# Shortening the end of the output-projection routine: where the second half's gained rows are kept, and how the final rows leave the chip

A Trainium2 kernel in Tile, reviewed for correctness before it was run.

## The reference

~~~python
import jax, jax.numpy as jnp
from jax import lax
import numpy as np
D_MODEL = 1024
BATCH = 1
SEQ = 512
DEPTH = 4
N_MIXERS = 3
GRID_W = 64
D_FF = -(-8 * D_MODEL // (3 * 256)) * 256
NORM_EPS = 1e-6
NEG_INF = -1e30
QBLK = 128
A_GROUPS = ((128, 1), (512, 4), (2048, 16))
A_NG = len(A_GROUPS)
A_HEAD_DIM = 64
A_HEADS = D_MODEL // A_HEAD_DIM
A_QKV = 3 * A_NG * A_HEADS * A_HEAD_DIM
B_HEAD_DIM = 128
B_HEADS = D_MODEL // B_HEAD_DIM
B_KV_HEADS = 2
B_ROPE_THETA = 10000.0
B_QKV = (B_HEADS + 2 * B_KV_HEADS) * B_HEAD_DIM
C_HEADS = 16
C_Q_LORA = 384
C_KV_LORA = 256
C_NOPE = 64
C_ROPE = 32
C_V = 64
C_ROPE_THETA = 10000.0
C_IN = C_Q_LORA + C_KV_LORA + C_ROPE
N_A = (DEPTH + 2) // 3
N_B = (DEPTH + 1) // 3
N_C = DEPTH // 3
kernel_name = 'hybrid_dilated_axial_mla_encoder'
def rms_norm(x, gain):
    xf = x.astype(jnp.float32)
    y = xf * lax.rsqrt(jnp.mean(xf * xf, axis=-1, keepdims=True) + NORM_EPS)
    return (y * gain.astype(jnp.float32)).astype(x.dtype)
def rope(x, pos, theta):
    dim = x.shape[-1]
    half = dim // 2
    freqs = jnp.power(jnp.float32(theta), -jnp.arange(half, dtype=jnp.float32) * 2.0 / dim)
    ang = pos[:, None] * freqs[None, :]
    cos = jnp.cos(ang)[:, None, :]
    sin = jnp.sin(ang)[:, None, :]
    x1 = x[..., :half].astype(jnp.float32)
    x2 = x[..., half:].astype(jnp.float32)
    return jnp.concatenate([x1 * cos - x2 * sin, x1 * sin + x2 * cos], axis=-1).astype(x.dtype)
def axial_rope(x, row, col, theta):
    half = x.shape[-1] // 2
    return jnp.concatenate([rope(x[..., :half], row, theta), rope(x[..., half:], col, theta)], axis=-1)
def alibi_slopes(n):
    return jnp.asarray(2.0 ** (-8.0 * np.arange(1, n + 1) / n), dtype=jnp.float32)
def dense_block_attention(q, k, v):
    B, S, KVH, G, dq = q.shape
    nblk = S // QBLK
    qb = q.reshape(B, nblk, QBLK, KVH, G, dq).transpose(1, 0, 2, 3, 4, 5)
    scale = dq ** -0.5
    def attend(qi):
        s = jnp.einsum('bqkgd,bskd->bkgqs', qi, k).astype(jnp.float32) * scale
        p = jax.nn.softmax(s, axis=-1)
        return jnp.einsum('bkgqs,bske->bqkge', p.astype(v.dtype), v)
    o = lax.map(attend, qb)
    return o.transpose(1, 0, 2, 3, 4, 5).reshape(B, S, -1)
def dilated_window_attention(q, k, v, window, dilation, slopes):
    B, S, H, dh = q.shape
    d = dilation
    radius = window // (2 * dilation)
    wb = radius
    L = S // d
    nb = -(-L // wb)
    Lp = nb * wb
    def by_residue(a):
        return a.reshape(B, L, d, H, dh).transpose(0, 2, 1, 3, 4)
    qb = jnp.pad(by_residue(q), ((0, 0), (0, 0), (0, Lp - L), (0, 0), (0, 0))).reshape(B, d, nb, wb, H, dh)
    def key_blocks(a):
        ap = jnp.pad(by_residue(a), ((0, 0), (0, 0), (wb, Lp - L + wb), (0, 0), (0, 0)))
        ap = ap.reshape(B, d, nb + 2, wb, H, dh)
        return jnp.concatenate([ap[:, :, :-2], ap[:, :, 1:-1], ap[:, :, 2:]], axis=3)
    kb = key_blocks(k)
    vb = key_blocks(v)
    s = jnp.einsum('bdnqhe,bdnche->bdnhqc', qb, kb).astype(jnp.float32) * (dh ** -0.5)
    a_idx = jnp.arange(wb)
    c_idx = jnp.arange(3 * wb)
    diff = c_idx[None, :] - wb - a_idx[:, None]
    j_idx = (jnp.arange(nb) * wb)[:, None] - wb + c_idx[None, :]
    valid = (jnp.abs(diff) <= radius)[None] & ((j_idx >= 0) & (j_idx < L))[:, None, :]
    dist = (jnp.abs(diff) * d).astype(jnp.float32)
    bias = -slopes[:, None, None] * dist[None]
    s = s + bias[None, None, None]
    s = jnp.where(valid[None, None, :, None], s, NEG_INF)
    lse = jax.nn.logsumexp(s, axis=-1)
    p = jnp.exp(s - lse[..., None])
    o = jnp.einsum('bdnhqc,bdnche->bdnqhe', p.astype(vb.dtype), vb)
    o = o.reshape(B, d, Lp, H, dh)[:, :, :L].transpose(0, 2, 1, 3, 4).reshape(B, S, H, dh)
    lse = lse.transpose(0, 1, 2, 4, 3).reshape(B, d, Lp, H)[:, :, :L].transpose(0, 2, 1, 3).reshape(B, S, H)
    return o, lse
def mixer_a(x, wqkv, wo):
    B, S, _ = x.shape
    qkv = (x @ wqkv).reshape(B, S, 3, A_NG, A_HEADS, A_HEAD_DIM)
    slopes = alibi_slopes(A_NG * A_HEADS).reshape(A_NG, A_HEADS)
    outs = []
    lses = []
    for g, (window, dilation) in enumerate(A_GROUPS):
        o, l = dilated_window_attention(qkv[:, :, 0, g], qkv[:, :, 1, g], qkv[:, :, 2, g], window, dilation, slopes[g])
        outs.append(o)
        lses.append(l)
    wgt = jax.nn.softmax(jnp.stack(lses, axis=0), axis=0)
    o = jnp.sum(wgt[..., None] * jnp.stack(outs, axis=0).astype(jnp.float32), axis=0)
    return o.reshape(B, S, -1).astype(x.dtype) @ wo
def mixer_b(x, wqkv, qnorm, knorm, wo):
    B, S, _ = x.shape
    qkv = x @ wqkv
    nq = B_HEADS * B_HEAD_DIM
    nk = B_KV_HEADS * B_HEAD_DIM
    q = qkv[..., :nq].reshape(B, S, B_HEADS, B_HEAD_DIM)
    k = qkv[..., nq:nq + nk].reshape(B, S, B_KV_HEADS, B_HEAD_DIM)
    v = qkv[..., nq + nk:].reshape(B, S, B_KV_HEADS, B_HEAD_DIM)
    q = rms_norm(q, qnorm)
    k = rms_norm(k, knorm)
    rows = S // GRID_W
    row = jnp.repeat(jnp.arange(rows, dtype=jnp.float32), GRID_W)
    col = jnp.tile(jnp.arange(GRID_W, dtype=jnp.float32), rows)
    q = axial_rope(q, row, col, B_ROPE_THETA)
    k = axial_rope(k, row, col, B_ROPE_THETA)
    q = q.reshape(B, S, B_KV_HEADS, B_HEADS // B_KV_HEADS, B_HEAD_DIM)
    return dense_block_attention(q, k, v) @ wo
def mixer_c(x, win, qnorm, kvnorm, wuq, wukv, wo):
    B, S, _ = x.shape
    c = x @ win
    cq = c[..., :C_Q_LORA]
    ckv = c[..., C_Q_LORA:C_Q_LORA + C_KV_LORA]
    kr = c[..., C_Q_LORA + C_KV_LORA:]
    q = (rms_norm(cq, qnorm) @ wuq).reshape(B, S, C_HEADS, C_NOPE + C_ROPE)
    kv = (rms_norm(ckv, kvnorm) @ wukv).reshape(B, S, C_HEADS, C_NOPE + C_V)
    pos = jnp.arange(S, dtype=jnp.float32)
    q = jnp.concatenate([q[..., :C_NOPE], rope(q[..., C_NOPE:], pos, C_ROPE_THETA)], axis=-1)
    kr = rope(kr[:, :, None, :], pos, C_ROPE_THETA)
    k = jnp.concatenate([kv[..., :C_NOPE], jnp.broadcast_to(kr, (B, S, C_HEADS, C_ROPE))], axis=-1)
    v = kv[..., C_NOPE:]
    return dense_block_attention(q[:, :, :, None, :], k, v) @ wo
def swiglu(x, wg, wu, wd):
    return (jax.nn.silu(x @ wg) * (x @ wu)) @ wd
def setup_inputs(seed: int = 0) -> dict:
    key = jax.random.key(seed)
    ks = jax.random.split(key, 20)
    f32 = jnp.float32
    def w(k, shape, fan_in):
        return jax.random.normal(k, shape, f32) * (fan_in ** -0.5)
    def g(k, shape):
        return 1.0 + 0.05 * jax.random.normal(k, shape, f32)
    return {
        'x': jax.random.normal(ks[0], (BATCH, SEQ, D_MODEL), f32),
        'norm_mix_pre': g(ks[1], (DEPTH, D_MODEL)),
        'norm_mix_post': g(ks[2], (DEPTH, D_MODEL)),
        'norm_ffn_pre': g(ks[3], (DEPTH, D_MODEL)),
        'norm_ffn_post': g(ks[4], (DEPTH, D_MODEL)),
        'ffn_wg': w(ks[5], (DEPTH, D_MODEL, D_FF), D_MODEL),
        'ffn_wu': w(ks[6], (DEPTH, D_MODEL, D_FF), D_MODEL),
        'ffn_wd': w(ks[7], (DEPTH, D_FF, D_MODEL), D_FF),
        'a_wqkv': w(ks[8], (N_A, D_MODEL, A_QKV), D_MODEL),
        'a_wo': w(ks[9], (N_A, A_HEADS * A_HEAD_DIM, D_MODEL), A_HEADS * A_HEAD_DIM),
        'b_wqkv': w(ks[10], (N_B, D_MODEL, B_QKV), D_MODEL),
        'b_qnorm': g(ks[11], (N_B, B_HEAD_DIM)),
        'b_knorm': g(ks[12], (N_B, B_HEAD_DIM)),
        'b_wo': w(ks[13], (N_B, B_HEADS * B_HEAD_DIM, D_MODEL), B_HEADS * B_HEAD_DIM),
        'c_win': w(ks[14], (N_C, D_MODEL, C_IN), D_MODEL),
        'c_qnorm': g(ks[15], (N_C, C_Q_LORA)),
        'c_kvnorm': g(ks[16], (N_C, C_KV_LORA)),
        'c_wuq': w(ks[17], (N_C, C_Q_LORA, C_HEADS * (C_NOPE + C_ROPE)), C_Q_LORA),
        'c_wukv': w(ks[18], (N_C, C_KV_LORA, C_HEADS * (C_NOPE + C_V)), C_KV_LORA),
        'c_wo': w(ks[19], (N_C, C_HEADS * C_V, D_MODEL), C_HEADS * C_V),
    }
def reference(x, norm_mix_pre, norm_mix_post, norm_ffn_pre, norm_ffn_post, ffn_wg, ffn_wu, ffn_wd,
              a_wqkv, a_wo, b_wqkv, b_qnorm, b_knorm, b_wo,
              c_win, c_qnorm, c_kvnorm, c_wuq, c_wukv, c_wo):
    h = x
    for i in range(DEPTH):
        kind = i % N_MIXERS
        j = i // N_MIXERS
        y = rms_norm(h, norm_mix_pre[i])
        if kind == 0:
            y = mixer_a(y, a_wqkv[j], a_wo[j])
        elif kind == 1:
            y = mixer_b(y, b_wqkv[j], b_qnorm[j], b_knorm[j], b_wo[j])
        else:
            y = mixer_c(y, c_win[j], c_qnorm[j], c_kvnorm[j], c_wuq[j], c_wukv[j], c_wo[j])
        h = h + rms_norm(y, norm_mix_post[i])
        y = swiglu(rms_norm(h, norm_ffn_pre[i]), ffn_wg[i], ffn_wu[i], ffn_wd[i])
        h = h + rms_norm(y, norm_ffn_post[i])
    return h
_drawn_inputs = setup_inputs
def setup_inputs(seed=0):
    import zlib
    import numpy as np
    out = dict(_drawn_inputs(seed))
    spreads = {}
    factors = {'b_knorm': 2.848, 'c_qnorm': 8.0}
    for name, (base, spread) in spreads.items():
        noise = np.random.default_rng([zlib.crc32(name.encode()), seed]).standard_normal(out[name].shape)
        drawn = base * np.exp(spread * noise) if base else spread * noise
        out[name] = __import__('jax').numpy.asarray(drawn.astype(out[name].dtype))
    for name, factor in factors.items():
        out[name] = (out[name] * factor).astype(out[name].dtype)
    return out
~~~

## The kernel before

This version passed the check below.

Parts that the change does not touch are left out, as marked.

~~~python
import math
from contextlib import ExitStack
import numpy as np
import concourse.bass as bass
import concourse.tile as tile
from concourse import mybir
from concourse.masks import make_identity
F32 = mybir.dt.float32
F32R = mybir.dt.float32r
AF = mybir.ActivationFunctionType
ALU = mybir.AluOpType
AX = mybir.AxisListType
P = 128
S = 512
D = 1024
NB = S // P
KD = D // P
DFF = 2816
NF = DFF // P
EPS = 1e-6
BIG = 1e34
A_HEADS = 16
A_NG = 3
B_HEADS = 8
C_HEADS = 16
# ... lines 26 to 28 left out
def const_tables():
# ... lines 30 to 41 left out
    def angles(pos, dim):
        half = dim // 2
        fr = np.power(f(10000.0), -np.arange(half, dtype=f) * f(2.0) / f(dim)).astype(f)
        return (pos.astype(f)[:, None] * fr[None, :]).astype(f)
    t = np.arange(S)
# ... lines 47 to 87 left out
class Net:
    def __init__(self, ctx, tc, a):
        self.tc, self.nc, self.a = tc, tc.nc, a
        nc = self.nc
        pool = lambda name, bufs, **k: ctx.enter_context(tc.tile_pool(name=name, bufs=bufs, **k))
# ... lines 93 to 96 left out
        pool("pad", 1).tile([P, 56], F32, name="pad")
        self.ps = pool("ps", 2, space=bass.MemoryType.PSUM)
        self.ident = self.base.tile([P, P], F32, name="ident")
        make_identity(nc, self.ident)
        self.mhalf = self.base.tile([P, 32], F32, name="mhalf")
        nc.vector.memset(self.mhalf, -0.5)
        self.h = [self.base.tile([P, D], F32, name=f"h{t}") for t in range(NB)]
        self.yh = self.base.tile([P, KD, S + 64], F32R, name="yh")
        self.yl = self.base.tile([P, KD, S + 64], F32R, name="yl")
# ... lines 106 to 109 left out
    def bank(self, tag):
        return self.ps.tile([P, 512], F32, tag=tag, name=self.uid("ps" + tag))
    def split(self, hi, lo, src, eng=None):
        nc = self.nc
        x = nc.scalar.activation(hi, src, AF.Copy)
        y = (eng or nc.vector).tensor_tensor(lo, src, hi.bitcast(F32), op=ALU.subtract)
        return x, y
    def behind(self, *ins):
# ... lines 118 to 121 left out
    def wtiles(self, pool=None, bufs=2):
        raw = self.wp.tile([P, 1024], F32, tag="raw", name=self.uid("raw"), bufs=3)
        if pool is None:
            hi = self.wp.tile([P, 1024], F32R, tag="whi", name=self.uid("whi"))
            lo = self.wp.tile([P, 1024], F32R, tag="wlo", name=self.uid("wlo"))
        else:
            hi, lo = [pool.tile([P, 1024], F32R, tag=f"wx{i}", name=self.uid("wx"), bufs=bufs) for i in range(2)]
        return raw, hi, lo
    def wload(self, src, shape, pool=None, bufs=2):
# ... lines 131 to 133 left out
        view = lambda x: x[:, :n].rearrange(
            f"p ({' '.join(names)}) -> p {' '.join(names)}", **dict(zip(names, shape)))
        self.nc.sync.dma_start(out=view(raw), in_=src)
        for c in (slice(0, n // 2), slice(n // 2, n)):
            self.split(hi[:, c], lo[:, c], raw[:, c])
        return view(hi), view(lo)
    def mm3(self, out, sh, sl, mh, ml, start, stop):
        nc = self.nc
        nc.tensor.matmul(out, sh, mh, start=start, stop=False)
        nc.tensor.matmul(out, sh, ml, start=False, stop=False)
        nc.tensor.matmul(out, sl, mh, start=False, stop=stop)
    def gain(self, row, pool, tag, eng=None):
        g = pool.tile([P, D], F32, tag=tag, name=self.uid("gain"), bufs=1)
        (eng or self.nc.gpsimd).dma_start(out=g, in_=row.partition_broadcast(P))
        return g
    def rstd(self, ss, n, count):
        nc = self.nc
        v = self.small.tile([P, 8], F32, tag="var", name=self.uid("var"))
        nc.vector.tensor_scalar(v[:, :n], ss, 1.0 / count, EPS, op0=ALU.mult, op1=ALU.add)
        r = self.small.tile([P, 8], F32, tag="rstd", name=self.uid("rstd"))
        nc.gpsimd.tensor_tensor(r[:, :n], v[:, :n], self.mhalf[:, :n], op=ALU.pow)
        return r
    def pre_norm(self, t, gain, fast=False):
        nc = self.nc
        yn = self.work.tile([P, D], F32, tag="yn", name=self.uid("yn"))
        hv = [slice(0, 512), slice(512, D)]
        ss = []
        for c in hv:
            ss.append(self.small.tile([P, 1], F32, tag="ss", name=self.uid("ss")))
            junk = self.work.tile([P, 512], F32, tag="junk", name=self.uid("junk"), bufs=1)
            nc.scalar.activation(junk, self.h[t][:, c], AF.Square, accum_out=ss[-1])
            if not fast:
                nc.gpsimd.tensor_tensor(yn[:, c], self.h[t][:, c], gain[:, c], op=ALU.mult)
        v = self.small.tile([P, 1], F32, tag="v0", name=self.uid("v0"))
        nc.vector.tensor_scalar(v, ss[0], 1.0 / D, EPS, op0=ALU.mult, op1=ALU.add)
        r = self.rstd2(ss[1], v)
        if fast:
            for c in hv:
                nc.vector.scalar_tensor_tensor(yn[:, c], self.h[t][:, c], r, gain[:, c], op0=ALU.mult, op1=ALU.mult)
        else:
            nc.scalar.activation(yn[:, hv[0]], yn[:, hv[0]], AF.Copy, scale=r)
            nc.gpsimd.tensor_scalar(yn[:, hv[1]], yn[:, hv[1]], r, 1.0, op0=ALU.mult, op1=ALU.mult)
        return yn
    def rstd2(self, ss, v0):
        nc = self.nc
        v = self.small.tile([P, 1], F32, tag="v1", name=self.uid("v1"))
        nc.vector.scalar_tensor_tensor(v, ss, 1.0 / D, v0, op0=ALU.mult, op1=ALU.add)
        r = self.small.tile([P, 1], F32, tag="r1", name=self.uid("r1"))
        nc.gpsimd.tensor_tensor(r, v, self.mhalf[:, 0:1], op=ALU.pow)
        return r
    def norm_t(self, t, yn, wrap):
        for i, tag in enumerate(("p", "o")):
            pt = self.bank(tag)
            for k in range(4):
                self.nc.tensor.transpose(pt[:, k * P:(k + 1) * P], yn[:, (4 * i + k) * P:(4 * i + k + 1) * P],
                                         self.ident)
            src = pt.rearrange("p (k t) -> p k t", k=4)
            ks = slice(4 * i, 4 * i + 4)
            ts = slice(t * P, (t + 1) * P)
            self.split(self.yh[:, ks, ts], self.yl[:, ks, ts], src)
            if wrap and t == 0:
                self.nc.scalar.activation(self.yh[:, ks, S:S + 64], self.yh[:, ks, 0:64].bitcast(F32), AF.Copy)
                self.nc.scalar.activation(self.yl[:, ks, S:S + 64], self.yl[:, ks, 0:64].bitcast(F32), AF.Copy)
    def rest(self, n=1):
        for _ in range(min(n, len(self.loads))):
            self.loads.pop(0)()
    def flush(self, n=NB):
        for _ in range(min(n, len(self.pending))):
            self.pending.pop(0)()
    def rows_out(self, yp, stat, nf, w, acc_in, final, late=None, R=5):
        nc = self.nc
        npair = nf // 2
        v0 = {}
        yt = {}
        gains = {}
        def load_gains():
            gains["post"] = self.gain(final[0], yp, "gpost")
            if final[1] is not None:
                gains["pre"] = self.gain(final[1], yp, "gpre")
        if final is not None and late is None:
            load_gains()
        def evac(t, half, bank):
            if t not in yt:
                yt[t] = acc_in[t] if acc_in else yp.tile([P, D], F32, tag=f"y{t}", name=self.uid("y"), bufs=1)
            hc = slice(half * 512, (half + 1) * 512)
            y = yt[t][:, hc]
            if final is None:
                if t % 2:
                    nc.vector.tensor_copy(y, bank)
                else:
                    nc.scalar.activation(y, bank, AF.Copy)
                return
            src = bank
            if acc_in:
                nc.vector.tensor_tensor(y, bank, y, op=ALU.add)
                src = y
            ss = self.small.tile([P, 1], F32, tag="ss", name=self.uid("ss"))
            junk = self.work.tile([P, 512], F32, tag="junk", name=self.uid("junk"), bufs=1)
            nc.scalar.activation(junk, src, AF.Square, accum_out=ss)
            nc.vector.tensor_tensor(y, src, gains["post"][:, hc], op=ALU.mult)
            if half == 0:
                v = self.small.tile([P, 1], F32, tag="vh", name=self.uid("vh"))
                nc.vector.tensor_scalar(v, ss, 1.0 / D, EPS, op0=ALU.mult, op1=ALU.add)
                v0[t] = v
                return
            r = self.rstd2(ss, v0[t])
            for c in (slice(0, 512), slice(512, D)):
                nc.vector.scalar_tensor_tensor(self.h[t][:, c], yt[t][:, c], r, self.h[t][:, c],
                                               op0=ALU.mult, op1=ALU.add)
        def one(bank, f, t, wt):
            sh, sl = stat(f)
            tb = slice(t * P, (t + 1) * P)
            self.mm3(bank, sh[:, tb], sl[:, tb], wt[0][:, f % 2, :], wt[1][:, f % 2, :], f == 0, f == nf - 1)
        def load(half, pr, pool=None):
            return self.wload(w[pr * 256:(pr + 1) * 256, half * 512:(half + 1) * 512]
                              .rearrange("(j p) c -> p j c", p=P), (2, 512), pool)
        ws, banks = {}, {}
        if late is None:
            banks = {t: self.bank("aass"[t]) for t in range(NB)}
            for pr in range(npair):
                wt = load(0, pr)
                for t in range(NB):
                    for f in (2 * pr, 2 * pr + 1):
                        one(banks[t], f, t, wt)
                    yield 1.3
        else:
            for tg in ((0, 1), (2, 3)):
                for t in tg:
                    banks[t] = self.bank("aass"[t])
                for f in range(nf - 1):
                    if f // 2 not in ws:
                        ws[f // 2] = load(0, f // 2)
                    for t in tg:
                        one(banks[t], f, t, ws[f // 2])
                    yield 1.3
            late()
            load_gains()
            for t in range(NB):
                one(banks[t], nf - 1, t, ws[npair - 1])
                yield 0.65
        for t in range(NB):
            evac(t, 0, banks[t])
        banks = {t: self.bank("popo"[t]) for t in range(NB)}
        R = min(R, npair)
        cut = npair - R if final is not None else npair
        for pr in range(cut):
            wt = load(1, pr)
            for t in range(NB):
                for f in (2 * pr, 2 * pr + 1):
                    one(banks[t], f, t, wt)
                yield 1.3
        if final is None:
            for t in range(NB):
                evac(t, 1, banks[t])
            return
        ws = {pr: load(1, pr, yp if pr < npair - 3 else None) for pr in range(cut, npair)}
        self.pending = []
        for t in range(NB):
            for pr in range(cut, npair):
                if pr == npair - 2 and t >= 2:
                    self.flush(1)
                for f in (2 * pr, 2 * pr + 1):
                    one(banks[t], f, t, ws[pr])
                yield 1.3
            evac(t, 1, banks[t])
            if "pre" not in gains:
                nc.sync.dma_start(out=self.a["out"][t * P:(t + 1) * P, :], in_=self.h[t])
            else:
                self.pending.append(lambda t=t, yn=self.pre_norm(t, gains["pre"], t > 1 and final[3]): self.norm_t(t, yn, final[2]))
    def ffn(self, i, final):
        nc, tc = self.nc, self.tc
        wg, wu, wd = self.a["ffn_wg"][i], self.a["ffn_wu"][i], self.a["ffn_wd"][i]
        with ExitStack() as es:
            hp = es.enter_context(tc.tile_pool(name=self.uid("hp"), bufs=13, reuse_waits="tile"))
            yp = es.enter_context(tc.tile_pool(name=self.uid("yp"), bufs=1, reuse_waits="tile"))
            hT = {}
            def gate_up(fp):
                wt = {}
                def load(m):
                    w = (wg, wu)[m]
                    wt[m] = [self.wload(w[kk * 512:(kk + 1) * 512, fp * 256:(fp + 1) * 256]
                                        .rearrange("(k p) f -> p k f", p=P), (4, 256)) for kk in range(2)]
                def mm(m, j, ms, t3=False):
                    for k in range(KD):
                        if t3 and k == 4:
                            self.flush(1)
                        wh, wl = wt[m][k // 4]
                        self.mm3(bk[m][j][:, ms], wh[:, k % 4, j * P:(j + 1) * P], wl[:, k % 4, j * P:(j + 1) * P],
                                 self.yh[:, k, ms], self.yl[:, k, ms], k == 0, k == KD - 1)
                bk = [[self.bank(t) for t in ("a", "s")], [self.bank(t) for t in ("p", "o")]]
                if fp == 0:
                    self.flush(len(self.pending) - 2)
                    load(0)
                    mm(0, 0, slice(0, 256))
                    mm(0, 1, slice(0, 256))
                    load(1)
                    mm(1, 0, slice(0, 256))
                    self.flush(1)
                    mm(1, 1, slice(0, 256), True)
                    for m in range(2):
                        for j in range(2):
                            mm(m, j, slice(256, 512))
                else:
                    for m in range(2):
                        load(m)
                        for j in range(2):
                            mm(m, j, slice(0, 512))
                for j in range(2):
                    f = 2 * fp + j
                    sg = yp.tile([P, 512], F32, tag="sg", name=self.uid("sg"), bufs=2)
                    nc.scalar.activation(sg, bk[0][j], AF.Silu)
                    nc.vector.tensor_tensor(sg, sg, bk[1][j], op=ALU.mult)
                    ht = hp.tile([P, 2, 512], F32R, tag="hT", name=self.uid("hT"))
                    self.split(ht[:, 0, :], ht[:, 1, :], sg)
                    hT[f] = ht
            c1 = 12
            stat = lambda c: lambda f: (hT[c + f][:, 0, :], hT[c + f][:, 1, :])
            for fp in range(c1 // 2):
                gate_up(fp)
            acc = [yp.tile([P, D], F32, tag=f"y{t}", name=self.uid("y")) for t in range(NB)]
            for _ in self.rows_out(yp, stat(0), c1, wd[:c1 * P, :], acc, None):
                pass
            for fp in range(c1 // 2, NF // 2):
                gate_up(fp)
            for _ in self.rows_out(yp, stat(c1), NF - c1, wd[c1 * P:, :], acc, final):
                pass
    def mixer_a(self, j, final):
        nc, tc = self.nc, self.tc
        w = self.a["a_wqkv"][j]
        yh, yl = self.yh, self.yl
        eo = ExitStack()
        op = eo.enter_context(tc.tile_pool(name=self.uid("aot"), bufs=7, reuse_waits="tile"))
        es = eo.enter_context(ExitStack())
        ap = es.enter_context(tc.tile_pool(name=self.uid("aat"), bufs=1, reuse_waits="tile"))
        dist = ap.tile([P, 512], F32, name=self.uid("dist"))
        kd = [[ap.tile([P, NB, 2, P], F32R, name=self.uid("kd")) for _ in range(2)] for _ in range(2)]
        pT = [ap.tile([P, 2, 512], F32R, name=self.uid("pT")) for _ in range(2)]
        st, oT, ot = {}, {}, {}
        done = set()
        self.odone = set()
        self.unit = -1
        new = lambda tag, shape, dt=F32R, bufs=1: ap.tile(shape, dt, tag=tag, name=self.uid(tag), bufs=bufs)
        def wait(n):
            while self.unit < n:
                yield "wait"
        def vproj(wt, dst):
            for cp in range(2):
                bk = self.bank("a")
                for ci in range(2):
                    tb = slice(64 + (2 * cp + ci) * P, 192 + (2 * cp + ci) * P)
                    for k in range(KD):
                        wh, wl = wt[k // 4]
                        self.mm3(bk[:, ci * 256:(ci + 1) * 256], yh[:, k, tb], yl[:, k, tb],
                                 wh[:, k % 4, :], wl[:, k % 4, :], k == 0, k == KD - 1)
                        if k % 2:
                            yield 0.65
                dst(cp, bk)
        def proj_v0(u):
            c0 = 2 * 3072 + u * 256
            wt = [self.wload(w[kk * 512:(kk + 1) * 512, c0:c0 + 256]
                             .rearrange("(k p) f -> p k f", p=P), (4, 256)) for kk in range(2)]
# ... lines 395 to 399 left out
            yield from gated(vproj(wt, dst), 8, 16 * u - 2)
            done.add(("v0", u))
        def proj_v12(p):
            vt = {}
# ... lines 404 to 411 left out
            for g in (1, 2):
# ... lines 413 to 420 left out
                vt[g] = self.work.tile([P, D], F32, tag="yn", name=self.uid("vt"))[:, :S]
# ... lines 422 to 424 left out
            def rest(tag="a"):
                turn(2, tag)
                done.add(("v12", p))
            st["turn"] = rest
        def gated(gen, n, unit):
# ... lines 430 to 441 left out
        def lo_scaled(out, src, hi):
            nc.vector.scalar_tensor_tensor(out, src, -0.125, hi.bitcast(F32), op0=ALU.mult, op1=ALU.subtract)
        def qk_evac(bk, g, s):
            for hh in range(2):
# ... lines 446 to 482 left out
        def filler():
            yield from proj_v0(0)
            yield from proj_v12(0)
            for p in range(1, 8):
                yield from after(proj_qk(p, 0, 0, 8 * p - 5))
                yield from proj_qk(p, 0, 1, 8 * p - 5)
                done.add(("x", p))
                if p % 2 == 0:
                    yield from proj_v0(p // 2)
                for g in (1, 2):
                    for s in range(2):
                        yield from proj_qk(p, g, s, 8 * p - 1)
                done.add(("yz", p))
                yield from proj_v12(p)
        def scores(p, hh, bp):
            hd = 2 * p + hh
            if hh == 0 and bp == 0:
                st["xs", p] = ap.tile([P, NB, 4], F32, tag="xs", name=self.uid("xs"), bufs=2)
                st["ml", p] = ap.tile([P, 2, 2, NB], F32, tag="ml", name=self.uid("ml"), bufs=2)
            xs, ml = st["xs", p], st["ml", p]
            if bp % 2 == 0:
                bias = st["bias"] = new("bias", [P, 256], F32, 2)
                parts = ((slice(0, 256), 0),) if bp == 0 else ((slice(0, 128), 1), (slice(128, 256), 2))
                for c, g in parts:
                    nc.gpsimd.tensor_scalar(bias[:, c], dist[:, (256 if bp else 0):][:, c], _slope(g, hd), 1.0,
                                            op0=ALU.mult, op1=ALU.mult)
            bias = st["bias"]
            sp = self.bank("s")
# ... lines 511 to 534 left out
            for pb, s_, bi, m, l in todo:
                nc.vector.tensor_tensor_reduce(out=pb, in0=s_, in1=bi, scale=1.0, scalar=3.0e38,
                                               op0=ALU.add, op1=ALU.min, accum_out=m)
            for pb, s_, bi, m, l in todo:
                nc.scalar.activation(pb, pb, AF.Exp, bias=m, scale=-1.0, accum_out=l)
            st["p", p, hh, bp] = pp
            if hh == 1 and bp == 3:
# ... lines 542 to 545 left out
                xn = ap.tile([P, NB, 4], F32, tag="xn", name=self.uid("xn"), bufs=2)
# ... lines 547 to 560 left out
        def values(p, hh, bp):
# ... lines 562 to 564 left out
            if bp == 1:
# ... lines 566 to 578 left out
                if hh == 0:
                    oT[p] = op.tile([P, S], F32, tag="ot", name=self.uid("ot"))
                nc.scalar.activation(oT[p][rows], out[64:], AF.Copy)
                nc.vector.tensor_tensor(oT[p][rows], out[:64], oT[p][rows], op=ALU.add)
                return
            if bp == 2:
# ... lines 585 to 599 left out
        def weigh(p):
# ... lines 601 to 603 left out
            sm = lambda s, sh: self.small.tile(sh, F32, tag=s, name=self.uid(s), bufs=2)
# ... lines 605 to 611 left out
            tt = sm("tt", [P, 2, 2, NB])
            nc.vector.tensor_tensor(tt[:, 0], dd[:, :, 0], ml[:, 1], op=ALU.mult)
            nc.vector.tensor_tensor(tt[:, 1], dd[:, :, 1], lx, op=ALU.mult)
            nc.vector.tensor_tensor(mm, tt[:, 0], tt[:, 1], op=ALU.add)
            nc.vector.reciprocal(mm, mm)
            nc.vector.tensor_tensor(dd, dd, mm.unsqueeze(2).to_broadcast([P, 2, 2, NB]), op=ALU.mult)
            st["dd", p] = dd
        def spread(p):
# ... lines 620 to 622 left out
            wr = self.small.tile([16, P], F32, tag="wr", name=self.uid("wr"), bufs=1)
# ... lines 624 to 645 left out
        def combine(p):
# ... lines 647 to 649 left out
            with self.behind(*st["last"]):
                (nc.gpsimd if p < 7 else nc.vector).tensor_tensor(x, x, wb[1], op=ALU.mult)
                nc.vector.tensor_tensor(o, o, wb[0], op=ALU.mult)
            nc.vector.tensor_tensor(o, o, x, op=ALU.add)
        def out_split(p):
            if p < 2:
                ot[p] = [op.tile([P, S], F32R, tag=f"os{p}{i}", name=self.uid("os"), bufs=1) for i in range(2)]
            else:
                ot[p] = yh[:, p, :S], yl[:, p, :S]
            with self.behind(*st["last"]):
                self.split(*ot[p], oT[p])
            self.odone.add(p)
        def ready(f):
            while len(self.odone) < min(f + 3, 7):
# ... lines 664 to 667 left out
        for n, (g, s) in enumerate(((0, 0), (0, 1), (1, 0), (1, 1))):
# ... lines 669 to 671 left out
            for k in range(KD):
                qk_mm(banks[g, s], wts[g, s], slice(0, 256), k)
                if (n, k) in ((2, 3), (3, 7)):
                    self.flush(1)
        nc.sync.dma_start(out=dist, in_=self.a["t_dist"])
        for hh in range(2):
            for x in kd[hh]:
# ... lines 679 to 745 left out
    def dense(self, ap, heads, get, M, G, before, each, end, lt=3, lv=5):
# ... lines 747 to 749 left out
        def scores(h, b):
# ... lines 751 to 754 left out
            m = self.small.tile([P, 1], F32, tag="m", name=self.uid("m"))
            nc.vector.tensor_reduce(m, sp, axis=AX.X, op=ALU.min)
            x = ap.tile([P, S], F32, tag="pr", name=self.uid("pr"), bufs=4 if G == 1 else 3)
            l = self.small.tile([P, 1], F32, tag="l", name=self.uid("l"))
            nc.scalar.activation(x, sp, AF.Exp, bias=m, scale=-1.0, accum_out=l)
            r = self.small.tile([P, 1], F32, tag="r", name=self.uid("r"))
            nc.vector.reciprocal(r, l)
            nc.gpsimd.tensor_scalar(x, x, r, 1.0, op0=ALU.mult, op1=ALU.mult)
            pr[h, b] = x
        def transposes(h, b):
# ... lines 765 to 769 left out
            if i == 0:
                pt[h, b // G] = [ap.tile([P, NB, G * P], F32R, tag=f"pt{n}", name=self.uid("pt"), bufs=4 if G == 1 else 3)
# ... lines 772 to 775 left out
        def values(h, b):
# ... lines 777 to 793 left out
            if b == NB - 1:
                o = ob.pop(h)
                if M < P:
                    x = ap.tile([M, S], F32, tag="os", name=self.uid("os"), bufs=1)
                    nc.scalar.activation(x, o[M:], AF.Copy)
                    nc.vector.tensor_tensor(x, o[:M], x, op=ALU.add)
                    o = x
                self.split(dst[0], dst[1], o)
                self.odone.add(h)
        for n in range(len(units) + lv):
            if n == len(units):
# ... lines 805 to 814 left out
    def mixer_tail(self, eo, es, w, final, ready, before_last=None, src=None):
        holder = {}
        def late():
# ... lines 818 to 820 left out
            holder["yp"] = eo.enter_context(self.tc.tile_pool(name=self.uid("yp"), bufs=1, reuse_waits="tile"))
        class YP:
            def tile(self, *a, **k):
                return holder["yp"].tile(*a, **k)
# ... lines 825 to 828 left out
    def mixer_b(self, j, final):
# ... lines 830 to 833 left out
        qo = eo.enter_context(tc.tile_pool(name=self.uid("bqo"), bufs=1, reuse_waits="tile"))
        qT = [qo.tile([P, 8, S], F32R, name=self.uid("qT")) for _ in range(2)]
        es = eo.enter_context(ExitStack())
        qp = es.enter_context(tc.tile_pool(name=self.uid("bqk"), bufs=1, reuse_waits="tile"))
        ap = es.enter_context(tc.tile_pool(name=self.uid("bpr"), bufs=2, reuse_waits="tile"))
        kT = [qp.tile([P, 2, S], F32R, name=self.uid("kT")) for _ in range(2)]
        vv = [qp.tile([P, NB, 256], F32R, name=self.uid("vv")) for _ in range(2)]
        tabs = {}
        gs = {}
        for nm, src in (("c", "t_bcos"), ("s", "t_bsin")):
            t = qp.tile([P, NB, P], F32, name=self.uid("tab"))
            nc.sync.dma_start(out=t, in_=self.a[src].rearrange("(b p) e -> p b e", p=P))
            tabs["q", nm] = t
        kp = es.enter_context(ExitStack())
        kpool = kp.enter_context(tc.tile_pool(name=self.uid("bk"), bufs=1, reuse_waits="tile"))
        for who, src, sc in (("k", "b_knorm", 1.0), ("q", "b_qnorm", -(P ** -0.5))):
            g = qp.tile([P, 2, P], F32, name=self.uid("g"))
            nc.sync.dma_start(out=g[:, 0, :], in_=self.a[src][j].partition_broadcast(P))
            if sc != 1.0:
                nc.vector.tensor_scalar(g[:, 0, :], g[:, 0, :], sc, None, op0=ALU.mult)
            g4 = g.rearrange("p x (a s f) -> p x a s f", a=2, s=2)
            for s in range(2):
                nc.vector.tensor_copy(g4[:, 1, :, s, :], g4[:, 0, :, 1 - s, :])
            for x, nm in enumerate("cs"):
                src_t = tabs["q", nm]
                t = kpool.tile([P, NB, P], F32, name=self.uid("tab")) if who == "k" else src_t
                nc.vector.tensor_tensor(t, src_t, g[:, x, :].unsqueeze(1).to_broadcast([P, NB, P]), op=ALU.mult)
                tabs[who, nm] = t
        def rope(bk, n, t, who, dst, d0):
            x = bk[:, :n * P].rearrange("p (h e) -> p h e", h=n)
            ss = self.small.tile([P, 4], F32, tag="ssh", name=self.uid("ssh"))
            junk = self.work.tile([P, 512], F32, tag="junk", name=self.uid("junk"), bufs=1)
# ... lines 866 to 868 left out
            xn = ap.tile([P, 4, P], F32, tag="xn", name=self.uid("xn"))[:, :n, :]
            nc.vector.tensor_tensor(xn, x, r[:, :n].unsqueeze(2).to_broadcast([P, n, P]), op=ALU.mult)
            xs = ap.tile([P, 4, P], F32, tag="xs", name=self.uid("xs"), bufs=1)[:, :n, :]
            x5 = xn.rearrange("p h (a s f) -> p h a s f", a=2, s=2)
            o5 = xs.rearrange("p h (a s f) -> p h a s f", a=2, s=2)
            st = tabs[who, "s"][:, t, :].rearrange("p (a s f) -> p a s f", a=2, s=2)
            for a_ in range(2):
                for s in range(2):
                    nc.vector.tensor_tensor(o5[:, :, a_, s, :], x5[:, :, a_, 1 - s, :],
                                            st[:, a_, s, :].unsqueeze(1).to_broadcast([P, n, 32]), op=ALU.mult)
            nc.vector.tensor_tensor(xn, xn, tabs[who, "c"][:, t, :].unsqueeze(1).to_broadcast([P, n, P]),
                                    op=ALU.mult)
            nc.vector.tensor_tensor(xn, xn, xs, op=ALU.add)
            def tr():
                tp = self.bank("p")
# ... lines 884 to 890 left out
        def chunk(ci):
# ... lines 892 to 912 left out
            trs.pop(0)()
            done.add(ci)
        self.flush(len(self.pending) - 2)
        kv = Filler(chunk(0), done)
# ... lines 917 to 922 left out
        ap2 = es.enter_context(tc.tile_pool(name=self.uid("bat"), bufs=2, reuse_waits="tile"))
# ... lines 924 to 935 left out
        def before(h, b):
            if h == 4 and b == 0:
                q1.run(1e9)
        def each(n, half):
            if n < 16:
                q1.run(0.55)
# ... lines 942 to 947 left out
    def mixer_c(self, j, final):
# ... lines 949 to 954 left out
        cp = es.enter_context(tc.tile_pool(name=self.uid("cc"), bufs=1, reuse_waits="tile"))
        cT = [cp.tile([P, 5, S], F32R, name=self.uid("cT")) for _ in range(2)]
        kT = [[cp.tile([P, S], F32R, name=self.uid("kT")) for _ in range(2)] for _ in range(4)]
        tq = cp.tile([P, S], F32, name=self.uid("tq"))
        nc.sync.dma_start(out=tq, in_=a["t_cq"])
        tkr = cp.tile([P, NB, 64], F32, name=self.uid("tkr"))
        nc.sync.dma_start(out=tkr, in_=a["t_ckr"].rearrange("(b p) e -> p b e", p=P))
        pre = es.enter_context(ExitStack())
        cw = pre.enter_context(tc.tile_pool(name=self.uid("cw"), bufs=2, reuse_waits="tile"))
        gains = {}
        for k0, nm, n in ((0, "c_qnorm", 384), (3, "c_kvnorm", 256)):
            gains[k0] = cw.tile([P, n], F32, name=self.uid("cg"), bufs=1)
            nc.sync.dma_start(out=gains[k0], in_=a[nm][j].partition_broadcast(P))
        def normed(t, bk, n, k0, extra):
            ss = self.small.tile([P, 1], F32, tag="ss", name=self.uid("ss"))
            junk = self.work.tile([P, 512], F32, tag="junk", name=self.uid("junk"), bufs=1)
            nc.scalar.activation(junk[:, :n], bk[:, :n], AF.Square, accum_out=ss)
            r = self.rstd(ss, 1, n)
            cn = cw.tile([P, S], F32, tag="cn", name=self.uid("cn"), bufs=4)
            nc.vector.scalar_tensor_tensor(cn[:, :n], bk[:, :n], r[:, 0:1], gains[k0],
                                           op0=ALU.mult, op1=ALU.mult)
            nk = n // P
            if extra:
                x = bk[:, 256:288]
                xs = cw.tile([P, 32], F32, tag="cx", name=self.uid("xs"))
                nc.vector.tensor_tensor(xs[:, :16], bk[:, 272:288], tkr[:, t, 32:48], op=ALU.mult)
                nc.vector.tensor_tensor(xs[:, 16:], bk[:, 256:272], tkr[:, t, 48:64], op=ALU.mult)
                nc.vector.tensor_tensor(cn[:, 256:288], x, tkr[:, t, :32], op=ALU.mult)
                nc.vector.tensor_tensor(cn[:, 256:288], cn[:, 256:288], xs, op=ALU.add)
                nc.vector.tensor_copy(cn[:, 288:320], cn[:, 256:288])
            def tr():
# ... lines 986 to 1036 left out
        ap = es.enter_context(tc.tile_pool(name=self.uid("ca"), bufs=2, reuse_waits="tile"))
# ... lines 1038 to 1042 left out
        def proj_kv(p):
            if p % 2 == 0:
                u = p // 2
                raw, hi, lo = self.wtiles()
                rv = raw.rearrange("p (k h c e) -> p k c h e", k=2, h=4, c=2)
                nc.sync.dma_start(out=raw.rearrange("p (k f) -> p k f", k=2),
                                  in_=wukv[:, u * 512:(u + 1) * 512].rearrange("(k p) f -> p k f", p=P))
                wv = [x.rearrange("p (k c f) -> p k c f", k=2, c=2) for x in (hi, lo)]
# ... lines 1051 to 1054 left out
                v = [ap.tile([P, NB, 2, 2, 64], F32R, tag="v", name=self.uid("v"), bufs=3) for _ in range(2)]
# ... lines 1056 to 1071 left out
            h2 = (p % 2) * 2
            hc = slice(h2 * 64, h2 * 64 + P)
            bk = bank(p)
            for k in range(2):
                self.mm3(bk, wv[0][:, k, 0, hc], wv[1][:, k, 0, hc],
                         cT[0][:, 3 + k, :], cT[1][:, 3 + k, :], k == 0, k == 1)
                yield 0.65
# ... lines 1079 to 1081 left out
        def proj_q(p):
            raw, hi, lo = self.wtiles()
            rv = raw[:, :576].rearrange("p (k h e) -> p k h e", k=3, h=2)
            nc.sync.dma_start(out=rv, in_=wuq[:, p * 192:(p + 1) * 192]
                              .rearrange("(k p) (h e) -> p k h e", p=P, h=2))
            hv = hi[:, :768].rearrange("p (k h e) -> p k h e", k=3, h=2)
# ... lines 1088 to 1090 left out
            for hh in range(2):
# ... lines 1092 to 1096 left out
                qf = ap.tile([P, S], F32, tag="qf", name=self.uid("qf"))
                nc.vector.tensor_tensor(qf, bk, tq, op=ALU.mult)
                q = [ap.tile([P, S], F32R, tag=f"q{i}", name=self.uid("q")) for i in range(2)]
                self.split(q[0], q[1], qf, nc.gpsimd if p else None)
                qT[2 * p + hh] = q
                done.add(2 * p + hh)
        for _ in proj_kv(0):
            pass
# ... lines 1105 to 1123 left out
        def before(h, b):
            if b == 0:
                fill.until(h)
        def each(n, half):
            self.cstep = n + 1
            if n < 56:
# ... lines 1130 to 1138 left out
    def run(self, stages):
        nc, a = self.nc, self.a
        self.dram = None
        def pre(st):
            kind, j, i = st
            return a["norm_ffn_pre" if kind == "F" else "norm_mix_pre"][i]
        def post(st):
            kind, j, i = st
            return a["norm_ffn_post" if kind == "F" else "norm_mix_post"][i]
        wrap = stages[0][0] == "A"
        self.pending = []
        with self.tc.tile_pool(name="gp", bufs=1, reuse_waits="tile") as gp:
            def first(t):
                yn = {}
                def load():
                    nc.sync.dma_start(out=self.h[t], in_=a["x"][t * P:(t + 1) * P, :])
                    if t == 0:
                        self.g0 = self.gain(pre(stages[0]), gp, "gpre", nc.sync)
                    yn[0] = self.pre_norm(t, self.g0, True)
                def turn():
# ... lines 1159 to 1173 left out
        for n, st in enumerate(stages):
            nxt = stages[n + 1] if n + 1 < len(stages) else None
            final = (post(st), pre(nxt) if nxt else None, bool(nxt) and nxt[0] == "A", bool(nxt) and nxt[0] in "AF")
            kind, j, i = st
            run = {"F": self.ffn, "A": self.mixer_a, "B": self.mixer_b, "C": self.mixer_c}[kind]
# ... lines 1179 to 1182 left out
MANUAL = "AF"
STAGES = [("A", 0, 0), ("F", 0, 0), ("B", 0, 1), ("F", 0, 1), ("C", 0, 2), ("F", 0, 2), ("A", 1, 3), ("F", 0, 3)]
def net_kernel(tc, a, stages=STAGES):
    with ExitStack() as ctx:
        net = Net(ctx, tc, a)
        dp = ctx.enter_context(tc.tile_pool(name="dram", bufs=1, space=bass.MemoryType.DRAM))
        net.scr = [dp.tile([S, 4], F32, name=f"scr{i}") for i in range(2)]
        net.scw = [dp.tile([16, P], F32, name=f"scw{i}") for i in range(2)]
        net.run(stages)
_INS = ["x", "norm_mix_pre", "norm_mix_post", "norm_ffn_pre", "norm_ffn_post", "ffn_wg", "ffn_wu", "ffn_wd",
        "a_wqkv", "a_wo", "b_wqkv", "b_qnorm", "b_knorm", "b_wo", "c_win", "c_qnorm", "c_kvnorm", "c_wuq",
        "c_wukv", "c_wo"]
def kernel(**inputs):
# ... lines 1196 to 1202 left out
    for n, v in arrays.items():
        aps[n] = nc.dram_tensor(n, v.shape, mybir.dt.from_np(v.dtype), kind="ExternalInput").ap()
    aps["out"] = nc.dram_tensor("out", (S, D), F32, kind="ExternalOutput").ap()
# ... lines 1206 to 1210 left out
~~~

## The change

The change shortens the dependency chain that closes each output projection. For the second 512 columns the product with the post-norm gain goes to a scratch tile `gy` instead of back into the accumulator, so in the FFN the multiply need not wait for ScalarE's `Square` to finish reading the same columns. The residual update then takes its first half from `yt[t]` and its second from `gy`. In the last stage the store of each row block is split into two column halves issued from two queues, so the first half can leave as soon as it is updated.

~~~diff
--- before.py
+++ after.py
@@ -229,18 +229,18 @@
                 src = y
             ss = self.small.tile([P, 1], F32, tag="ss", name=self.uid("ss"))
             junk = self.work.tile([P, 512], F32, tag="junk", name=self.uid("junk"), bufs=1)
             nc.scalar.activation(junk, src, AF.Square, accum_out=ss)
-            nc.vector.tensor_tensor(y, src, gains["post"][:, hc], op=ALU.mult)
+            gy = y if half == 0 else yp.tile([P, 512], F32, tag="gy", name=self.uid("gy"), bufs=1)
+            nc.vector.tensor_tensor(gy, src, gains["post"][:, hc], op=ALU.mult)
             if half == 0:
                 v = self.small.tile([P, 1], F32, tag="vh", name=self.uid("vh"))
                 nc.vector.tensor_scalar(v, ss, 1.0 / D, EPS, op0=ALU.mult, op1=ALU.add)
                 v0[t] = v
                 return
             r = self.rstd2(ss, v0[t])
-            for c in (slice(0, 512), slice(512, D)):
-                nc.vector.scalar_tensor_tensor(self.h[t][:, c], yt[t][:, c], r, self.h[t][:, c],
-                                               op0=ALU.mult, op1=ALU.add)
+            for c, x in ((slice(0, 512), yt[t][:, :512]), (slice(512, D), gy)):
+                nc.vector.scalar_tensor_tensor(self.h[t][:, c], x, r, self.h[t][:, c], op0=ALU.mult, op1=ALU.add)
         def one(bank, f, t, wt):
             sh, sl = stat(f)
             tb = slice(t * P, (t + 1) * P)
             self.mm3(bank, sh[:, tb], sl[:, tb], wt[0][:, f % 2, :], wt[1][:, f % 2, :], f == 0, f == nf - 1)
@@ -296,9 +296,10 @@
                     one(banks[t], f, t, ws[pr])
                 yield 1.3
             evac(t, 1, banks[t])
             if "pre" not in gains:
-                nc.sync.dma_start(out=self.a["out"][t * P:(t + 1) * P, :], in_=self.h[t])
+                for c, eng in ((slice(0, 512), nc.sync), (slice(512, D), nc.scalar)):
+                    eng.dma_start(out=self.a["out"][t * P:(t + 1) * P, c], in_=self.h[t][:, c])
             else:
                 self.pending.append(lambda t=t, yn=self.pre_norm(t, gains["pre"], t > 1 and final[3]): self.norm_t(t, yn, final[2]))
     def ffn(self, i, final):
         nc, tc = self.nc, self.tc
~~~

## The check

The check is the build for the chip, then a run in the instruction-level simulator with its race detector on. The run must end, and the outputs must be finite and agree with the reference within bounds. The ways it can end:

A. it passes
B. a data race: two accesses to the same memory (SBUF, PSUM or DRAM) that nothing orders, a PSUM bank conflict among them
C. a semaphore race: a wait that different increments can meet, or an increment or clear that is not ordered with a wait and can change what the wait sees
D. deadlock or hang: instructions wait on each other for ever, whether the build finds the cycle, the simulator stops, or the run times out
E. NaN or inf turns up in an output or on the way
F. wrong values: finite, but they differ from the reference by more than the check allows
G. a read of memory that was never written or still holds another tile's data, or an access out of bounds
H. the build refuses the kernel: no space, an operand or instruction that the hardware rules do not allow, or a check of the builder such as low-precision accumulation
I. the chip stops the program with an error

## The review, before the run

**SBUF space (least trusted).** `gy` is a new tag in `yp`: [P, 512] F32, one slot, 2048 bytes per partition. The FFN is the tightest of the stages that can be counted.
- Base: `h` 16384, `yh` and `yl` 18432 each, `ident` 512 and `mhalf` 128 give 53888.
- `wp`: in `gate_up(0)` all four weight tiles stay live until the second column half, so `whi` and `wlo` need four slots each. With three `raw` slots that is 45056.
- `work`: two `yn` and one `junk` give 10240, assuming two slots for `yn`.
- `hp`: 13 × 4096 = 53248.
- `yp` before: `sg` 4096, `y0..y3` 16384, two gains 8192 and `wx0`/`wx1` 16384 give 45056.

The sum is 207488, and 209536 with `gy`. The Trainium skill's SBUF page gives about 208 KiB usable on trn2, which is 212992. That leaves 3456 bytes for `pad` (224) and the `small` pool.

`small` shows eleven tags on the default slot count, plus `wr` (512) and a few two-slot tags (about 320). At 32 bytes per slot it needs about 2300 bytes with four slots and 3000 with six. With eight it would need about 3700 and overflow. In code order `v0[t]` is held for four row blocks, so four slots or more are likely for `vh`. The pool line is not shown, so this stays open. It probably fits. The mixer tails open `yp` only after the attention pools close, so they have far more room.

**Slot reuse of `gy`.** Four row blocks share one slot. The next block's multiply must wait for this block's `scalar_tensor_tensor` to read `gy`. That read waits on `rstd2`, hence on VectorE, GpSimd and the `Square` of the same block. Nothing in that chain needs the next block's `gy`, so no cycle arises. Tile orders both sides.

**Mixer path.** `yp` may be the `YP` wrapper, which forwards `tile` to `holder["yp"]`. Every `evac` runs after `late()`, so the holder is filled. The second half of `yt[t]` is now never written there. It is also never read, because the update takes `yt[t][:, :512]` and `gy`. No unwritten bytes are consumed.

**FFN path.** With `acc_in`, `y` receives bank plus accumulator, then `src = y`. `Square` and the gain multiply both only read `y`, so the old write-after-read wait is gone and no new one is needed. Half 0 keeps `gy = y` and writes in place, so `yt[t][:, :512]` holds gained values when half 1 uses it.

**First `rows_out` in the FFN.** `final` is None, so `evac` returns before `gy` exists.

**Arithmetic.** `h + (src * gain) * r` is computed with the same operands and order as before. Both slices of `h` pair with [P, 512] inputs starting at partition 0. Rounding is unchanged.

**PSUM.** Bank readers are the same instructions, in the same order. Tags and counts do not change.

**Output DMA.** The halves cover columns 0..511 and 512..1023 of disjoint DRAM regions. Each waits for its own `h[t][:, c]` update, and `h[t]` is not written again in the last stage. The ScalarE queue may issue plain DMAs, with no cast or transpose here. On ACT the DMA can hold the next `Square` until VectorE updates `h[t]`. That update needs no later ACT work, so there is a delay but no deadlock.

**Next stage.** Pools that reuse `gy`'s bytes wait for its last reader, an instruction earlier in the program with no forward dependence. The deferred `norm_t` calls use `yn`, not `gy`.

Chances: A 0.76, B 0.02, C 0.01, D 0.03, E 0.01, F 0.02, G 0.01, H 0.13, I 0.01.

Forecast: A

## The result

The version passed the check.

## An earlier try

An earlier version of this change was refused by the build:

~~~text
ValueError: Not enough space for pool "aat_20" with 76.375 kb per partition, max_allocated=0 in MemoryType.SB. There was 74.46875 kb per partition left
  Pool allocated at kernel.py:368
  line 1208, in kernel: net_kernel(tc, aps)
  line 1187, in net_kernel: with ExitStack() as ctx:
~~~

From that version to this one:

~~~diff
--- before.py
+++ after.py
@@ -224,19 +224,19 @@
                     nc.scalar.activation(y, bank, AF.Copy)
                 return
             src = bank
             if acc_in:
                 nc.vector.tensor_tensor(y, bank, y, op=ALU.add)
                 src = y
             ss = self.small.tile([P, 1], F32, tag="ss", name=self.uid("ss"))
             junk = self.work.tile([P, 512], F32, tag="junk", name=self.uid("junk"), bufs=1)
             nc.scalar.activation(junk, src, AF.Square, accum_out=ss)
-            gy = y if half == 0 else self.work.tile([P, 512], F32, tag="gy", name=self.uid("gy"), bufs=1)
+            gy = y if half == 0 else yp.tile([P, 512], F32, tag="gy", name=self.uid("gy"), bufs=1)
             nc.vector.tensor_tensor(gy, src, gains["post"][:, hc], op=ALU.mult)
             if half == 0:
                 v = self.small.tile([P, 1], F32, tag="vh", name=self.uid("vh"))
                 nc.vector.tensor_scalar(v, ss, 1.0 / D, EPS, op0=ALU.mult, op1=ALU.add)
                 v0[t] = v
                 return
             r = self.rstd2(ss, v0[t])
             for c, x in ((slice(0, 512), yt[t][:, :512]), (slice(512, D), gy)):
                 nc.vector.scalar_tensor_tensor(self.h[t][:, c], x, r, self.h[t][:, c], op0=ALU.mult, op1=ALU.add)
~~~

## Which parts matter

Each of these was run through the same check:

- the change without its part at lines 240 to 242 (from `for c in (slice(0, 512), slice(512, D)):`) of the kernel before: read memory that it had not written, or went out of bounds ("RuntimeError: Attempt to read data for sbuf tensor y_840_5798 (id: 580) accessed memory that's potentially conflicting with /   - kd_24_152 (line 371, ")
- the change without its part at lines 300 to 300 (from `nc.sync.dma_start(out=self.a["out"][t * P:(t + 1) * P, :], in_=self.h[`) of the kernel before: passed the check

## Why

**The riskiest place was space, and it holds because of where `gy` lives.** It is [P, 512] F32, 2048 bytes per partition. In the earlier try it sat in `self.work`, a pool open for the whole program. The build then refused `aat_20`: 76.375 KiB asked, 74.46875 KiB left, so 1952 bytes short. Without `gy` there, 76.46875 KiB is left and the pool fits with 96 bytes spare. The passing version takes `gy` from `yp`. In `ffn` that pool closes with its `ExitStack`, so it never stands beside `aat`.

**The FFN is nearly as tight.** Add back `aot`: seven `ot` tiles and four `os` tiles, 22 KiB. About 98.47 KiB, or 100832 bytes, is then free before a stage opens its pools. The FFN asks 53248 for `hp` (13 × 4096). For `yp` it asks 47104: `sg` 4096, `y0..y3` 16384, two gains 8192, `wx0`/`wx1` 16384, `gy` 2048. The sum is 100352, leaving 480 bytes. By this count `bufs=2` on `gy` would not fit (not run). The 480 is derived, not printed by the tool, and assumes that no left-out line adds a tile to `aot` or to the FFN's two pools, or holds another pool open beside them.

**The residual update must read `gy`, not the second half of `yt[t]`.** In the mixers `acc_in` is empty, so `yt[t]` is a fresh `yp.tile([P, D], ...)`. Half 0 writes columns 0..511 through `gy = y`. For half 1 the product goes to `gy`, so columns 512..1023 are never written. The changed loop reads `yt[t][:, :512]` and `gy`, so nothing unwritten is consumed.

The run with the old loop restored decides this. Its read of `y_840_5798` was stopped because the bytes conflict with `kd_24_152`, allocated at line 371 in `mixer_a`. In the FFN those columns are written by `nc.vector.tensor_tensor(y, bank, y, op=ALU.add)`. There the same slip would have added rows without the post-norm gain (not run apart: the restored-loop run stopped on that read).

**One slot for `gy` over four row blocks.** In code order, block t writes `gy`, then `rstd2` makes `r`, then the second `scalar_tensor_tensor` reads `gy`. Block t+1's multiply comes later and waits for that read. What that read waits on, such as block t's own gain multiply, `Square`, variance and `pow`, comes earlier in code order and needs nothing from block t+1. No holder waits on a later writer, and the run ended.

**The FFN's dropped wait.** `Square` and the gain multiply now both only read `y` in half 1. Nothing later in the stage writes those columns, so no ordering is missing. The race detector found none.

**Numbers.** Each element is still `(src * gain) * r + h` in F32, with the same operands.

**The split store.** The two DMAs write disjoint columns of `out`, and each reads its own columns of `h[t]` after their update. The run with the single store restored also passed, so the split is not needed for a right result, and the check found no harm in it.

**Not settled.** No timing is shown, so whether the chain became shorter is unknown. The spare room in the mixer tails is not printed either.

## On a chip

The simulator pass does not show any gain in time from the extra tile or the second store queue; nothing shown measures it. In the mixers the ScalarE `Square` and the VectorE multiply still read one PSUM bank, as before the change. The Trainium skill's PSUM page says overlapping reads of one bank and quadrant by two engines raise an error on the chip, so the generated order between these two must hold there as well.

## The review in hindsight

The forecast was right. The deciding step was the mixer paragraph: the second half of `yt[t]` "is now never written there. It is also never read". The run with the old loop restored confirms that dependence directly.

The space count was sound and pointed at the right kind of risk. It left 3456 bytes for `pad` and `small`; the earlier try's error implies about 2976 of those are taken, by the same base count and 208 KiB limit, which leaves 480. The review said the pool line was not printed and kept 0.13 on a refusal, which was fair.

It called the FFN the tightest of the stages that can be counted. The build message shows the attention pool of `mixer_a` is tighter, with 96 bytes spare. That does not touch this version, because `gy` does not exist while that pool is open, and much of that pool's code is left out.

## What to carry to other kernels

When a scratch tile is added, count it against every pool open during its pool's lifetime: the same 2 KiB was refused in the program-long `work` pool and fitted in the stage-long `yp`. When a result is moved from part of a tile to a new tile, change every reader in the same step. The old columns may then never be written, and here the left-over read landed on bytes of an attention tile.
